# A change to a kernel

A Trainium2 kernel in Tile. Each change is traced through the code before it is run; then its result is given, and at the end why.

## The inputs

From the reference program:

~~~python
D_MODEL = 1024
BATCH = 1
SEQ = 128
DEPTH = 1
DEC_BATCH = 1
DEC_SEQ = 2048
PAST_LEN = 128
GRID_W = 64
MIX_WIDTH = D_MODEL
A_WIDTH = MIX_WIDTH // 2
B_WIDTH = MIX_WIDTH - A_WIDTH
HEAD_DIM = 64
A_HEADS = A_WIDTH // HEAD_DIM
DECAY_LORA = 64
ICLR_LORA = 64
IN_WIDTH = 4 * A_WIDTH + 4 * B_WIDTH
IN_SPLITS = tuple(int(s) for s in np.cumsum([A_WIDTH] * 4 + [B_WIDTH] * 3))
NORM_EPS = 1e-6
GN_EPS = 64e-5
kernel_name = "bidir_rwkv7_shortconv_hybrid_dit_step"
_drawn_inputs = setup_inputs
def setup_inputs(seed: int = 0) -> dict:
    key = jax.random.key(seed)
    ks = jax.random.split(key, 32)
    f32 = jnp.float32
    L = DEPTH
    def nrm(k, shape, s):
        return jax.random.normal(k, shape, f32) * s
    return {
        "x_prompt": nrm(ks[0], (BATCH, SEQ, D_MODEL), 1.0),
        "x_sample": nrm(ks[1], (DEC_BATCH, DEC_SEQ, D_MODEL), 1.0),
        "c": nrm(ks[2], (DEC_BATCH, D_MODEL), 1.0),
        "state_wkv": nrm(ks[3], (DEC_BATCH, DEPTH, 2, A_HEADS, HEAD_DIM, HEAD_DIM), 0.5),
        "c_ctx": nrm(ks[4], (D_MODEL,), 1.0),
        "w_ada": nrm(ks[5], (L, D_MODEL, 3 * D_MODEL), 0.5 * D_MODEL ** -0.5),
        "b_ada": nrm(ks[6], (L, 3 * D_MODEL), 0.02),
        "norm_g": 1.0 + nrm(ks[7], (L, D_MODEL), 0.02),
        "w_in": nrm(ks[8], (L, D_MODEL, IN_WIDTH), D_MODEL ** -0.5),
        "shift_mu": jax.random.uniform(ks[9], (L, 3, A_WIDTH), f32),
        "decay_w0": jax.random.uniform(ks[10], (L, 2, A_WIDTH), f32, -4.0, 1.0),
        "decay_down": nrm(ks[11], (L, 2, D_MODEL, DECAY_LORA), D_MODEL ** -0.5),
        "decay_up": nrm(ks[12], (L, 2, DECAY_LORA, A_WIDTH), 0.5 * DECAY_LORA ** -0.5),
        "iclr_bias": nrm(ks[13], (L, 2, A_WIDTH), 0.5),
        "iclr_down": nrm(ks[14], (L, 2, D_MODEL, ICLR_LORA), D_MODEL ** -0.5),
        "iclr_up": nrm(ks[15], (L, 2, ICLR_LORA, A_WIDTH), 0.5 * ICLR_LORA ** -0.5),
        "kk_scale": 0.85 + nrm(ks[16], (L, A_WIDTH), 0.05),
        "ka_scale": 1.0 + nrm(ks[17], (L, A_WIDTH), 0.05),
        "bonus_rk": nrm(ks[18], (L, A_WIDTH), 0.1),
        "gn_w": 1.0 + nrm(ks[19], (L, A_WIDTH), 0.02),
        "gn_b": nrm(ks[20], (L, A_WIDTH), 0.02),
        "conv_w": nrm(ks[21], (L, 3, B_WIDTH), 3.0 ** -0.5),
        "w_out": nrm(ks[22], (L, MIX_WIDTH, D_MODEL), MIX_WIDTH ** -0.5),
        "final_g": 1.0 + nrm(ks[23], (D_MODEL,), 0.02),
    }
def setup_inputs(seed=0):
    import zlib
    import numpy as np
    out = dict(_drawn_inputs(seed))
    spreads = {}
    factors = {'state_wkv': 8.0, 'gn_w': 8.0, 'gn_b': 8.0, 'final_g': 2.904}
    for name, (base, spread) in spreads.items():
        noise = np.random.default_rng([zlib.crc32(name.encode()), seed]).standard_normal(out[name].shape)
        drawn = base * np.exp(spread * noise) if base else spread * noise
        out[name] = __import__('jax').numpy.asarray(drawn.astype(out[name].dtype))
    for name, factor in factors.items():
        out[name] = (out[name] * factor).astype(out[name].dtype)
    return out
~~~

## The kernel

This version passes the check below. Parts that the changes do not touch are left out, as marked.

~~~python
import numpy as np
from contextlib import ExitStack
import concourse.bass as bass
from concourse import mybir
from concourse.masks import make_identity
F32 = mybir.dt.float32
F32R = mybir.dt.float32r
BF16 = mybir.dt.bfloat16
AF = mybir.ActivationFunctionType
ALU = mybir.AluOpType
PSUM = bass.MemoryType.PSUM
DRAM = bass.MemoryType.DRAM
# ... lines 13 to 22 left out
OPS = dict(al0=0, rh0=1, ka0=2, be0=3, be1=0, ka1=1, rh1=2, al1=3)
class Ctx:
    pass
class Pool:
    def __init__(self, K, name, side, bufs=1, space=None):
        kw = dict(space=space) if space else {}
# ... lines 29 to 32 left out
def phase1(K):
    nc, tc, A, S = K.nc, K.tc, K.A, K.S
    V, G, P, T = nc.vector, nc.gpsimd, nc.scalar, nc.tensor
# ... lines 36 to 47 left out
    nc.sync.dma_start(vec[:], A["vec"])
    ones = tp.tile([128, 128], F32, tag="pv", name="ones", bufs=1)
    nc.sync.dma_start(ones[:], A["cst"][:, 0:128])
# ... lines 51 to 62 left out
    def ts(o, i, s1, s2=None, o0=ALU.mult, o1=ALU.add, eng=V):
        if s2 is None:
# ... lines 65 to 79 left out
    def load_up():
        raw = ta_.tile([128, 2, 2, 512], F32, tag="x", name="upraw", bufs=1)
        for h in range(2):
            nc.sync.dma_start(raw[h * 64:h * 64 + 64], A["wup"].rearrange("n (d p) c -> p n d c", d=2))
# ... lines 84 to 91 left out
    def load_w(cb):
        w = wp.tile([128, 2, 8, 128], F32R, tag="w", name=f"w{cb}_{K.u()}", bufs=4)
# ... lines 94 to 96 left out
        raw = wp.tile([128, 8, 128], F32, tag="wr", name=f"wr{cb}_{K.u()}", bufs=2)
        nc.sync.dma_start(raw[:], A["win"][cb])
        P.copy(w[:, 0], raw[:])
# ... lines 100 to 103 left out
    def make_h(j, x):
        t0, n = BLK[j]
        xt, rt = x
# ... lines 107 to 109 left out
        for k in range(8):
            if k == 4:
                yield
            gs, sh = gsh[k // 4]
            for a, b, s in segs:
                c = slice(a, b)
                V.scalar_tensor_tensor(xt[:, k, c], xt[:, k, c], gs[:, k % 4, s:s + 1], rt[:, c], ALU.mult, ALU.mult)
                P.activation(hh[:, 0, k, c], xt[:, k, c], AF.Identity, bias=sh[:, k % 4, s:s + 1])
                V.scalar_tensor_tensor(hh[:, 1, k, c], xt[:, k, c], sh[:, k % 4, s:s + 1], hh[:, 0, k, c].bitcast(F32), ALU.add, ALU.subtract)
        yield
    def dense(w, hh, n, nm):
        ps = pmm.tile([128, 384], F32, tag="mm", name=f"mm{nm}_{K.u()}")
# ... lines 122 to 135 left out
    def load_x(j, pool=ta_, tag="x"):
        t0, n = BLK[j]
        xt = pool.tile([128, 8, 384], F32, tag=tag, name=f"x{j}")
        nc.sync.dma_start(xt[:, :, :n], A["xt"].rearrange("(k p) t -> p k t", p=128)[:, :, t0:t0 + n])
        return xt
    scp = cp.tile([128, 8, 32], F32, name="scp")
    G.memset(scp[:], 0.0)
    V.tensor_copy(scp[:, :, 0:2], sc[:])
    sel = cp.tile([128, 2], F32, name="sel")
    nc.sync.dma_start(sel[:], A["cst"][:, 512:514])
    def mod_rows(ps, wt, ks):
        for i, k in enumerate(ks):
            q = 32 * (k % 4)
            T.matmul(ps[q:q + 32, :], scp[:, k, :], wt[:, i, :], start=k < 4, stop=k >= 4)
    def parts_of(t_, n, nm, eng):
        hi = ta_.tile([128, 384], F32R, tag="hsh", name=f"hsh{nm}", bufs=1)
        lo = ta_.tile([128, 384], F32R, tag="vt", name=f"hsl{nm}", bufs=1)
        P.copy(hi[:, :n], t_[:, :n])
        eng.tensor_tensor(lo[:, :n], t_[:, :n], hi[:, :n].bitcast(F32), ALU.subtract)
        return hi, lo
    def part_sum(o, t_, n, nm, eng=G):
        hi, lo = parts_of(t_, n, nm, eng)
# ... lines 158 to 161 left out
    def norm(j, xt, eng=G):
# ... lines 163 to 165 left out
        for k in range(1, 8):
            sq = ta_.tile([128, 384], F32, tag="t", name=f"sqx{j}_{k}", bufs=2)
# ... lines 168 to 170 left out
        rt = ta_.tile([128, 384], F32, tag="kk", name=f"rt{j}", bufs=1)
        P.activation(rt[:, :n], ps[:, :n], AF.Sqrt, bias=eps[:], scale=1.0 / 1024)
        for c in range(0, n, 128):
            V.reciprocal(rt[:, c:c + 128], rt[:, c:c + 128])
        return xt, rt
# ... lines 176 to 181 left out
    def first_products(ws, ks):
        n = BLK[0][1]
        if ks[0] == 0:
            psf.extend(pmm.tile([128, 384], F32, tag="mm", name=f"mmf{i}_{K.u()}") for i in range(len(ws)))
# ... lines 186 to 188 left out
    for i, b in enumerate((0, 2, 1, 3)):
        pr = pmm.tile([128, 512], F32, tag="mm", name=f"psrow{b}")
        for k2 in range(2):
            wt = hsl[i][:, k2 * 4:k2 * 4 + 4] if i < 3 else hsl[k2 + 1][:, 8:12]
            nc.sync.dma_start(wt, A["wada"][b][:, k2 * 4:k2 * 4 + 4])
# ... lines 194 to 201 left out
        rows = tp.tile([128, 512], F32, tag="pv", name=f"modrow{b}", bufs=1)
        V.tensor_copy(rows[:], pr[:])
# ... lines 204 to 206 left out
        for cb in range(4):
            T.matmul(psm[hf][:, b // 2 * 4 + cb, :], rows[:, cb * 128:(cb + 1) * 128], sel[:], start=True, stop=True)
        if b >= 2:
            gs = cp.tile([128, 4, 2], F32, name=f"gs{hf}")
            sh = cp.tile([128, 4, 2], F32, name=f"sh{hf}")
            ad = lambda v: vec[:, v + hf * 4:v + hf * 4 + 4].unsqueeze(2).broadcast_to((128, 4, 2))
            V.tensor_tensor(sh[:], psm[hf][:, 0:4, :], ad(V_BSH), ALU.add)
            V.tensor_tensor(gs[:], psm[hf][:, 4:8, :], ad(V_BSC), ALU.add)
            V.scalar_tensor_tensor(gs[:], gs[:], 1.0, ad(V_NG), ALU.add, ALU.mult)
            gsh.append((gs, sh))
        if i == 0:
            xb[0] = norm(0, x0, V)
        if i == 1:
            h0 = make_h(0, xb[0])
            next(h0)
            xb[1] = norm(1, x1, V)
            first_products(wlora, range(4))
    next(h0)
# ... lines 225 to 229 left out
    for t_ in rawl:
        G.memset(t_[:, :, 0:1], 0.0)
        G.memset(t_[:, :, 65:66], 0.0)
    for t_ in rawc:
        G.memset(t_[:, 0:1], 0.0)
        G.memset(t_[:, 129:130], 0.0)
    NPP = 1
    pp = [[ca.tile([128, 6, 65], F32, name=f"pp{d}_{i}") for i in range(NPP)] for d in range(2)]
    for d in range(2):
        for t_ in pp[d]:
            G.memset(t_[:, :, 64 * d:64 * d + 1], 1.0)
    carry = cp.tile([128, 2, 3, 64], F32, name="vcarry")
    cnt = dict(raw=0, rawc=0, pp=0)
# ... lines 243 to 248 left out
    def shifted(ps, j, mi, g, nm, bufs=2):
# ... lines 250 to 253 left out
        P.copy(rp[:, :R, 1:65], ps[:, lo:n].rearrange("p (r c) -> p r c", c=64))
        q1 = tp.tile([128, 384], F32, tag="q1", name=f"q1{nm}_{K.u()}", bufs=2)
        P.activation(q1[:, :n], ps[:, :n], AF.Identity, scale=dcol(D_MU1 + mi * 4 + g))
        s = tp.tile([128, 384], F32, tag="sh", name=f"sh{nm}_{K.u()}", bufs=2)
        G.tensor_tensor(s[:, lo:n].rearrange("p (r c) -> p r c", c=64), rp[:, :R, 0:64], rp[:, :R, 2:66], ALU.add)
        if lo:
            rc = rot(rawc, "rawc")
            P.copy(rc[:, 1:129], ps[:, 0:128])
            V.tensor_tensor(s[:, 0:128], rc[:, 0:128], rc[:, 2:130], ALU.add)
        o = ta_.tile([128, 384], F32, tag=f"o{nm}", name=f"o{nm}_{K.u()}", bufs=bufs)
        V.scalar_tensor_tensor(o[:, :n], s[:, :n], dcol(D_MUH + mi * 4 + g), q1[:, :n], ALU.mult, ALU.add)
        return o
    def spill(name, g, j, t_, nm):
        t0, n = BLK[j]
        dst = S[f"ops{name[2]}"][OPS[name]] if name in OPS else S[name]
        nc.sync.dma_start(dst[g * 128:(g + 1) * 128, t0:t0 + n], t_[:, :n])
    def groupA(g, j, ws, hh, lw, pre):
        t0, n = BLK[j]
        nch = n // 64
        tl = lambda tag, b=1: (tp if tag == "sg" else ta_).tile([128, 384], F32, tag=tag, name=f"{tag}_{g}_{j}_{K.u()}", bufs=b)
# ... lines 274 to 278 left out
        pss = part_sum(onr, sq, n, f"s{g}_{j}")
# ... lines 280 to 288 left out
        for d in range(2):
            cs = slice(g * 128, g * 128 + 128)
            def lup(which):
                ps = pmm.tile([128, 384], F32, tag="mm", name=f"up{which}_{K.u()}")
# ... lines 293 to 331 left out
            kds.append(kd)
# ... lines 333 to 335 left out
        psb = part_sum(onr, bs, n, f"b{g}_{j}")
        vS = shifted(dense(wv, hh, n, "v"), j, 2, g, "v", 1)
        psv = pax.tile([128, 3, 128], F32, tag="ax", name=f"psv{g}_{j}")
        for i in range(n // 128):
            T.transpose(psv[:, i, :], vS[:, i * 128:(i + 1) * 128], idt[:])
        vt = ta_.tile([128, 3, 128], F32, tag="vt", name=f"vt{g}_{j}", bufs=1)
        c0 = 1 if lat_off(j) else 0
        if c0:
            P.copy(vt[:, 0], psv[:, 0])
        heads = lambda x: x[:, c0:n // 128].rearrange("p i (h c) -> p i h c", h=2)
        m = n // 128 - c0
        mn = ta_.tile([128, 3, 2], F32, tag="vmean", name=f"vmean{g}_{j}", bufs=1)
        V.tensor_reduce(mn[:, :m], heads(psv), mybir.AxisListType.X, ALU.add)
        V.scalar_tensor_tensor(heads(vt), mn[:, :m].unsqueeze(3).broadcast_to((128, m, 2, 64)), -1.0 / 64, heads(psv), ALU.mult, ALU.add)
        nc.sync.dma_start(S["vt"][t0:t0 + n, g * 128:(g + 1) * 128].rearrange("(a p) c -> p a c", p=128), vt[:, :n // 128])
        psg = dense(wg, hh, n, "g")
        tg = tl("sg", 2)
        P.activation(tg[:, :n], psg[:, :n], AF.Tanh, scale=0.5)
        sg = tg
        V.scalar_tensor_tensor(sg[:, :n], tg[:, :n], 1.0, psg[:, :n], ALU.add, ALU.mult)
        spill("sg", g, j, sg, "sg")
        q = tl("sp", 4)
        V.tensor_tensor(q[:, :n], psb[:, :n], vS[:, :n], ALU.mult)
        V.scalar_tensor_tensor(q[:, :n], q[:, :n], dcol(D_GBH + g), sg[:, :n], ALU.add, ALU.mult)
        spill("q", g, j, q, "q")
    def groupB(g, j, ws, hh):
# ... lines 362 to 364 left out
        tl = lambda tag, b=1: tp.tile([128, 384], F32, tag=tag, name=f"{tag}_{g}_{j}_{K.u()}", bufs=b)
# ... lines 366 to 369 left out
        P.copy(ct[:, :n], psc[:, :n])
# ... lines 371 to 379 left out
        else:
            pv = tp.tile([128, 8, 64], F32, tag="pv", name=f"pv{g}_{j}", bufs=1)
            V.tensor_tensor(pv[:, 2:2 + R, :], r3(ct[:, lo:n]), r3(psu[:, lo:n]), ALU.mult)
        psg = dense(wg, hh, n, "gb")
        tg = tl("sg", 2)
        P.activation(tg[:, :n], psg[:, :n], AF.Tanh, scale=0.5)
        sg = tg
        V.scalar_tensor_tensor(sg[:, :n], tg[:, :n], 1.0, psg[:, :n], ALU.add, ALU.mult)
# ... lines 388 to 394 left out
        if not vert:
# ... lines 396 to 399 left out
            V.tensor_tensor(o[:, :n], o[:, :n], sg[:, :n], ALU.mult)
# ... lines 401 to 403 left out
        bsv = tp.tile([128, 7, 64], F32, tag="bsv", name=f"bsv{g}_{j}", bufs=1)
        V.tensor_tensor(bsv[:, 1:1 + R, :], r3(sg[:, lo:n]), r3(psb[:, lo:n]), ALU.mult)
        if lo:
            V.tensor_tensor(o[:, 0:128], o[:, 0:128], sg[:, 0:128], ALU.mult)
            V.tensor_tensor(yb[:, 0:128], o[:, 0:128], psb[:, 0:128], ALU.mult)
            nc.sync.dma_start(S["mixT"][512 + g * 128:640 + g * 128, 0:128], yb[:, 0:128])
        gi = g - 2
        first = j == 0
        last = j == 5
        if first:
            V.memset(pv[:, 1, :], 0.0)
            r0 = 2
        else:
            cr = carry[:, gi]
# ... lines 418 to 422 left out
        ov = tp.tile([128, 7, 64], F32, tag="ob", name=f"ov{g}_{j}", bufs=1)
# ... lines 424 to 430 left out
        else:
            V.tensor_copy(carry[:, gi, 0:2, :], pv[:, R:R + 2, :])
            V.tensor_copy(carry[:, gi, 2, :], bsv[:, R, :])
# ... lines 434 to 436 left out
    def gate_rows():
        for b in range(2):
            pr = pmm.tile([128, 512], F32, tag="mm", name=f"psgr{b}")
            for k2 in range(4):
                wt = wp.tile([128, 2, 512], F32, tag="wr", name=f"wgate{b}{k2}", bufs=2)
                nc.sync.dma_start(wt[:], A["wada"][4 + b][:, k2 * 2:k2 * 2 + 2])
                mod_rows(pr, wt, (k2 * 2, k2 * 2 + 1))
                yield
            rows = tp.tile([128, 512], F32, tag="pv", name=f"gaterow{b}", bufs=1)
            P.copy(rows[:], pr[:])
            pg = pmm.tile([2, 512], F32, tag="mm", name=f"psgate{b}")
            T.matmul(pg[:], sel[:], rows[:], start=True, stop=True)
            gr = tp.tile([2, 512], F32, tag="pv", name=f"gate{b}", bufs=1)
            nc.sync.dma_start(gr[:], A["bgate"][:, b * 512:(b + 1) * 512].broadcast_to((2, 512)))
# ... lines 451 to 453 left out
    def run(gen):
        for _ in gen:
            pass
    def lora_down(j, wd, wi, pre):
        n = BLK[j][1]
        nm = j % 2
        lw = [ta_.tile([128, 384], F32R, tag=f"lw{i}_{nm}", name=f"lw{i}_{j}") for i in range(4)]
        for which, (w, fn) in enumerate(((wd, AF.Tanh), (wi, AF.Copy))):
            ps = pre[which] if pre else dense(w, hs[j], n, f"l{which}")
            f = ta_.tile([128, 384], F32, tag="sq", name=f"lf{which}_{j}", bufs=1)
            P.activation(f[:, :n], ps[:, :n], fn)
            for d in range(2):
                a, b = slice(d * 64, d * 64 + 64), slice(64 - d * 64, 128 - d * 64)
                t_ = lw[which * 2 + d]
                V.tensor_copy(t_[a, :n], f[a, :n])
                V.tensor_tensor(t_[b, :n], f[a, :n], t_[a, :n].bitcast(F32), ALU.subtract)
        return lw
    for t3, js in enumerate(THIRD):
# ... lines 472 to 474 left out
        for j in js:
            if j not in hs:
                if t3 == 0:
                    pre[0] = psf[2:]
                    ws = ws0 + [load_w(cb) for cb in (8, 12)]
                    nc.sync.dma_start(smask[:], A["cst"][:, 128:512])
# ... lines 481 to 484 left out
        for g in range(4):
            if t3 or g:
                ws = [load_w(cb + g) for cb in (4, 0, 8, 12)]
            for j in js:
                groupA(g, j, ws, hs[j], lws[j], pre.pop(j, None))
# ... lines 490 to 494 left out
        for g in range(4):
            ws = [load_w(cb + g) for cb in (20, 24, 28, 16)]
            for j in js:
                groupB(g, j, ws, hs[j])
                for _ in range(4 if t3 == 2 else 1):
                    next(early, None)
# ... lines 501 to 504 left out
        for _ in early:
# ... lines 506 to 508 left out
def layout(I):
# ... lines 510 to 515 left out
    win = np.ascontiguousarray(w.reshape(8, 128, 34, 128).transpose(2, 1, 0, 3))
    wup = np.stack([f("decay_up")[0].reshape(128, 512), f("iclr_up")[0].reshape(128, 512)])
    wada = np.ascontiguousarray(f("w_ada")[0].reshape(8, 128, 6, 512).transpose(2, 1, 0, 3))
    b = f("b_ada")[0]
    rows = [f("shift_mu")[0].reshape(-1), f("decay_w0")[0].reshape(-1), f("iclr_bias")[0].reshape(-1), f("kk_scale")[0],
            f("ka_scale")[0], f("bonus_rk")[0], f("gn_w")[0], f("gn_b")[0], f("conv_w")[0].reshape(-1), f("norm_g")[0],
            b[:1024], b[1024:2048], f("c")[0], f("c_ctx")]
    vec = np.ascontiguousarray(np.concatenate(rows).reshape(NV, 128).T)
    cst = np.zeros((128, 519), np.float32)
    cst[:64, :64] = 1
    cst[64:, 64:128] = 1
    for s in range(2):
        cst[s::32, 512 + s] = 1
        cst[np.arange(128) // 32 % 2 == s, 514 + s] = 1
    odd = np.arange(128) // 16 % 2
    cst[:, 516], cst[:, 517], cst[:, 518] = 1 - odd, odd, odd - 1
    cst[:, 128:512] = (np.arange(384) % 64 != 0).astype(np.float32)
    return dict(x=x, xt=xt, win=win, wup=wup, wada=wada, vec=vec, cst=cst)
SCR = {}
for _d in range(2):
    SCR[f"ops{_d}"] = (4, 512, NT)
# ... lines 537 to 546 stand in the diff
    D = nc.sync.dma_start
    MF, MG, ME = (0, 1), (0, 1), (2, 3)
    B = Ctx()
    O = Ctx()
    O.scaled = None
    def setup_first():
        O.r0 = Pool(K, "p2r0", "right")
        O.rI = Pool(K, "p2rI", "right")
        O.r1 = Pool(K, "p2r1", "right")
        O.pm = Pool(K, "p2m", "right", 2, PSUM)
        B.msk = O.r0.tile([128, 4, 128], F32, name="msk")
        B.mkg = O.r0.tile([128, 2, 128], F32, name="mkg")
        for i, j in enumerate((0, 2, 4, 5)):
            D(B.msk[:, i], A["msk"][:, j, 0:128])
        for i, j in enumerate((1, 3)):
            D(B.mkg[:, i], A["msk"][:, j, 64:192])
        B.I2 = O.r0.tile([128, 64], F32, name="I2")
        D(B.I2[:], A["i2"])
        B.idt = O.r0.tile([128, 128], F32, name="idt2")
        D(B.idt[:], A["idt"])
        B.hm = O.r0.tile([128, 2], F32, name="hm")
        D(B.hm[:], A["cst"][:, 514:516])
        B.ph = O.r0.tile([128, 3], F32, name="ph")
        D(B.ph[:], A["cst"][:, 516:519])
        B.slots = []
        for i in range(2):
            new_slot(O.r0)
        B.rr = ring(O.r1, 2, [128, 5, 8, 64], "rr", presetR)
    def new_slot(pool):
        i = len(B.slots)
        B.slots.append([tuple(pool.tile([128, 8, w], F32, tag=f"{n}{i}{d}", name=f"{n}{i}{d}", bufs=1) for n, w in (("F", 128), ("GA", 128), ("Q", 64))) for d in range(2)])
    def spare(i, name, dt):
        tags = ["F10", "GA10", "F11", "GA11", "F00", "F01", "GA00", "GA01"]
        if i >= 8:
            return O.rI.tile([128, 1024], dt, tag="ab", name=name, bufs=2)
        return O.r0.tile([128, 1024], dt, tag=tags[i], name=name, bufs=1)
    def setup_rest():
        O.l0 = Pool(K, "p2l0", "left")
        O.l1 = Pool(K, "p2l1", "left")
        O.p2 = Pool(K, "p2s", "left", 2, PSUM)
        O.pS = Pool(K, "p2S", "left", 4, PSUM)
        O.r2 = Pool(K, "p2r2", "right")
        new_slot(O.r2)
        cp = O.l0
        vec = cp.tile([128, 4], F32, name="vec2")
        D(vec[:], A["vec"][:, V_GW:V_GW + 4])
        B.gwh = cp.tile([128, 4], F32, name="gwh")
        V.tensor_scalar(B.gwh[:], vec[:], 0.5, None, ALU.mult)
        B.geps = cp.tile([128, 1], F32, name="geps")
        V.memset(B.geps[:], 64e-5)
# ... lines 597 to 604 stand in the diff
    def ring(pool, n, shape, name, init=None):
        l = [pool.tile(shape, F32, name=f"{name}{i}") for i in range(n)]
# ... lines 607 to 616 stand in the diff
            if k in ON_DVE:
                V.tensor_scalar(dst, src, -1.0, None, ALU.mult)
            else:
                P.activation(dst, src, AF.Copy, scale=-1.0)
        else:
            (V.tensor_copy if k in ON_DVE else P.copy)(dst, src)
    def zero(t_):
        G.memset(t_[:], 0.0)
    i2b = lambda n: B.I2[:].unsqueeze(1).broadcast_to((128, n, 64))
    def presetR(t_):
        V.tensor_copy(t_[:, 4], i2b(8))
    def presetS(t_):
        for hd in range(2):
            V.tensor_copy(t_[0:64, 0, hd], B.I2[0:64].unsqueeze(1).broadcast_to((64, 8, 64)))
    def tl(shape, tag, b, pool=None, dt=F32):
        return (pool or O.l0).tile(shape, dt, tag=tag, name=f"{tag}_{K.u()}", bufs=b)
    stages = []
    for p in range(4):
        for b in range(4):
            stages.append([(0, [(p, 2 + 8 * b + u) for u in range(8)], b), (1, [(p, 2 + 8 * (3 - b) + u) for u in range(8)], 3 - b)])
    stages.insert(15, [(d, [(u // 2, u % 2) for u in range(8)], None) for d in range(2)])
    def load(dst, d, k, units, part):
        a, b = part.start, part.stop
        p, c0 = units[0]
        n = len(units)
        src = S[f"ops{d}"][k]
        if p == units[-1][0]:
            D(dst[part], src[p * 128 + a:p * 128 + b, c0 * 64:(c0 + n) * 64].rearrange("p (u t) -> p u t", t=64))
        else:
            src = src[p * 128:(p + n // 2) * 128, 0:128].rearrange("(g p) t -> p g t", p=128)[part]
            for u in range(2):
                D(dst[part].rearrange("p (g u) t -> p u g t", u=2)[:, u], src[:, :, u * 64:u * 64 + 64])
    def load_v(dst, units):
        if units[0][0] == units[-1][0]:
            p, c0 = units[0]
            D(dst.rearrange("t u h v -> t u (h v)"), S["vt"][c0 * 64:(c0 + 8) * 64, p * 128:(p + 1) * 128].rearrange("(u t) c -> t u c", t=64))
        else:
            for u in range(2):
                D(dst.rearrange("t (g u) h v -> t u g (h v)", u=2)[:, u], S["vt"][u * 64:u * 64 + 64, :].rearrange("t (g c) -> t g c", g=4))
    H0, H1, FULL = slice(0, 64), slice(64, 128), slice(0, 128)
    def load_stk(t_, g, k):
        p, c0 = g.units[0]
        src = S[f"ops{g.d}"][k]
        if p == g.units[-1][0]:
            D(t_[0:64, 1].rearrange("c h u t -> c h (u t)"), src[p * 128:p * 128 + 128, c0 * 64:(c0 + 8) * 64].rearrange("(h c) t -> c h t", h=2))
            return
        for i in range(4):
            D(t_[0:64, 1, :, 2 * i:2 * i + 2].rearrange("c h u t -> c h (u t)"), src[i * 128:i * 128 + 128, c0 * 64:(c0 + 2) * 64].rearrange("(h c) t -> c h t", h=2))
    def half(g, n):
        h = n if g.d == 0 else 1 - n
        return slice(h * 4, h * 4 + 4)
    def partL(s, gis=(0, 1)):
        if s not in sts:
            sts[s] = Ctx()
            sts[s].g = []
        st = sts[s]
        for gi in gis:
            d, units, blk = stages[s][gi]
            g = Ctx()
            st.g.append(g)
            g.d, g.units, g.blk = d, units, blk
            g.rr = B.rr()
            if blk is None:
                for k in range(4):
                    load(g.rr[:, k], d, k, units, FULL)
            else:
                p, c0 = units[0]
# ... lines 684 to 695 stand in the diff
                        for e, er in enumerate((H0, H1)):
                            u = 2 * a + e
                            T.matmul(dst(h, a, er), w[hr_, u, :], x(hr_, u), start=True, stop=True)
            def banks(nm):
                return [O.pm.tile([128, 4, 128], F32, tag="m", name=f"ps{nm}{s}_{gi}_{h}") for h in range(2)]
            def transposes():
                ps = banks("Q")
                tiles(lambda h, a, er: ps[h][er, a, 0:64], rr[:, 3], lambda hr_, u: rr[hr_, 4, u, :])
                for h in range(2):
                    copy("q", g.Q[:, h * 4:h * 4 + 4], ps[h][:, :, 0:64])
            def product(dst, w, x, mask, nm, c0):
                ps = banks(nm)
                tiles(lambda h, a, er: ps[h][er, a, :].rearrange("p (a b) -> p a b", b=64), w, lambda hr_, u: x[hr_, :, u, :])
                for h in range(2):
                    if c0:
                        copy("f", dst[:, h * 4:h * 4 + 4, 0:c0], ps[h][:, :, 0:c0])
                    V.tensor_tensor(dst[:, h * 4:h * 4 + 4, c0:], ps[h][:, :, c0:], mask[:, c0:].unsqueeze(1).broadcast_to((128, 4, 128 - c0)), ALU.mult)
            def blocks():
# ... lines 714 to 724 stand in the diff
        zt = st.zt = tl([128, 16, 32], "zt", 2, O.rI)
        zf = zt[:].rearrange("p a b -> p (a b)")
        tmp = tl([128, 512], "ztmp", 1, O.rI)
        dg = tl([128, 16], "dgp", 1, O.rI)
        G.memset(zt[:], 0.0)
        G.tensor_copy(zf[:, 0:512:34], B.ph[:, 0:1].broadcast_to((128, 16)))
        G.tensor_copy(dg[:], ab[:].rearrange("p j i -> p (j i)")[:, 1:1024:66])
        G.tensor_scalar(zf[:, 1:512:34], dg[:], B.ph[:, 2:3], B.ph[:, 1:2], ALU.mult, ALU.add)
        tv = tmp[:].rearrange("p (j m) -> p j m", m=16)
        G.tensor_tensor(tv, ab[:, :, 0:32:2], dg[:].unsqueeze(1).broadcast_to((128, 32, 16)), ALU.mult)
        G.tensor_tensor(ab[:, :, 1:32:2], ab[:, :, 1:32:2], tv, ALU.subtract)
        for m in range(15):
            j, kn, n = 2 * m, m + 1, 30 - 2 * m
            tv = tmp[:, :kn * 2 * n].rearrange("p (q r i) -> p q r i", r=2, i=n)
            G.tensor_tensor(tv, ab[:, j:j + 2, j + 2:32].unsqueeze(1).broadcast_to((128, kn, 2, n)),
                            zt[:, :kn, j:j + 2].unsqueeze(3).broadcast_to((128, kn, 2, n)), ALU.mult)
# ... lines 741 to 765 stand in the diff
            tc.add_manual_dep(r.ins, O.scaled.name, mybir.DependencyInfo(mybir.DependencyClass.NoSync, mybir.DependencyReason.DATA), reason="order")
        V.transpose(zd[:], zr[:])
# ... lines 768 to 774 stand in the diff
                T.matmul(pu[r1, u, :], st.g[u // 8].GA[r0, u % 8, 96:128], zr[r0, u, :], start=True, stop=True)
        for r0, r1 in rows:
            copy("u", B.bu[r1], pu[r1])
        yield
        pw = O.p2.tile([128, 16, 32], F32, tag="s", name=f"psW{s}")
        for u in range(16):
            for r0, r1 in rows:
                T.matmul(pw[r0, u, :], B.bu[r1, u, :], zd[r1, u, :], start=True, stop=True)
        for r0, r1 in rows:
            copy("n", zb[r0, :, 32:64], pw[r0], True)
        yield
    def partB(s, st):
        for gi, g in enumerate(st.g):
            pool, tag = (O.pm, "m") if gi and s < NST - 3 else (O.p2, "s")
            px = [pool.tile([128, 4, 128], F32, tag=tag, name=f"psX{s}_{gi}_{e}") for e in range(2)]
            for a in range(4):
                for e, er in enumerate((H0, H1)):
                    for hd, hr_ in enumerate((H0, H1)):
# ... lines 793 to 799 stand in the diff
                for gi, g in enumerate(st.g):
                    us = half(g, n)
                    k = (h2 if g.d == 0 else 1 - h2) * 2
                    pe = O.p2.tile([128, 2, 2, 128], F32, tag="s", name=f"psE{s}_{gi}_{n}{h2}")
                    for i in range(2):
                        for hd in range(2):
                            for b, r in enumerate((H0, H1)):
                                T.matmul(pe[r, i, hd, :].rearrange("p (b t) -> p b t", b=2), g.lt[:, b, hd, us.start + k + i], g.rt[:, :, hd, us.start + k + i], start=True, stop=True)
                    V.tensor_tensor(g.E[n][:, k:k + 2].rearrange("p a b c -> p (a b) c"), pe[:].rearrange("p a b c -> p (a b) c"),
                                    B.msk[:, ME[g.d]].unsqueeze(1).broadcast_to((128, 4, 128)), ALU.mult)
                yield
    ynew = {}
    sts = {}
    held = {}
    pend = []
    def partS(s, st, nxt):
        sp = {}
        for i in range(8):
            for gi, g in enumerate(st.g):
                d = g.d
                ctx = g.blk is None
                u = i % 4 * 2 + i // 4 if ctx else i
                u = u if d == 0 else 7 - u
                p, c = g.units[u]
                if ctx:
                    first = c == (0 if d == 0 else 1)
                    lastc = not first
                else:
                    first = c == (2 if d == 0 else 33)
                    lastc = c == (33 if d == 0 else 2)
                sv = g.sv
                n, k = (u // 4 if d == 0 else 1 - u // 4), u % 4
# ... lines 832 to 847 stand in the diff
                    for r in (H0, H1):
# ... lines 849 to 855 stand in the diff
                            held[gi] = tl([64, 2, 64], "held", 2)
                            dst = held[gi][:]
                        else:
                            dst = nxt.g[gi].sv[0:64, 0 if d == 0 else 7]
                    else:
                        dst = sv[0:64, u + (1 if d == 0 else -1)]
                    r = V.tensor_tensor(dst, sp[gi][0:64, q], B.pc[0:64, d, 2 * p:2 * p + 2, c:c + 1].broadcast_to((64, 2, 64)), ALU.mult)
                    O.scaled = r.ins
                    if ctx and lastc:
                        D(S["nst"][:, d, 2 * p:2 * p + 2, :], so[:])
                if i % 4 == 3:
                    outputs(g.units[0][0], g.blk, m, sp[gi])
            yield
# ... lines 869 to 875 stand in the diff
        if m in there:
            V.tensor_tensor(y[r], src, y[r], ALU.add)
        else:
            copy("o", y[r], src)
        there.append(m)
        if len(there) == 4:
            ynew.pop((p, blk))
            pend.append(finish(p, blk, y))
    def finish(p, blk, y):
        t0 = NCTX + 512 * blk if blk is not None else 0
        sg = tl([128, 512], "sg", 1)
        if blk is None:
            parts = [(pp_, slice(pp_ * 128, pp_ * 128 + 128)) for pp_ in range(4)]
        else:
            parts = [(p, slice(0, 512))]
        def fetch(nm, t_):
            if blk is None:
                D(t_[:].rearrange("p (g t) -> p g t", t=128), S[nm][:, 0:128].rearrange("(g p) t -> p g t", p=128))
            else:
                D(t_[:], S[nm][p * 128:(p + 1) * 128, t0:t0 + 512])
        fetch("sg", sg)
        heads = lambda x: x.rearrange("p q (h v) -> p (q h) v", h=2)
        per_head = lambda x: x[:].unsqueeze(2).broadcast_to((128, 8, 64))
        if blk is None:
            mn = tl([128, 8], "ymn", 1)
            V.tensor_reduce(mn[:], heads(y[:]), mybir.AxisListType.X, ALU.add)
            V.scalar_tensor_tensor(heads(y[:]), per_head(mn), -1.0 / 64, heads(y[:]), ALU.mult, ALU.add)
        w = tl([128, 4, 128], "w", 1)
        P.activation(w[:], y[:], AF.Square)
# ... lines 905 to 910 stand in the diff
        V.tensor_tensor(heads(y[:]), heads(y[:]), per_head(ss), ALU.mult)
        q = tl([128, 512], "w", 1)
        fetch("q", q)
        yield
        pt = O.p2.tile([128, 512], F32, tag="s", name=f"psT{K.u()}")
        idm = B.idt[:]
        for i in range(4):
            if blk is None:
                dst = pt[:, i * 128:i * 128 + 128]
            else:
# ... lines 921 to 927 stand in the diff
        V.tensor_tensor(o[:], o[:], q[:], ALU.add)
        if blk is None:
            D(S["mixT"][0:512, 0:128].rearrange("(g p) t -> p g t", p=128), o[:].rearrange("p (g t) -> p g t", t=128))
        else:
            D(S["mixT"][p * 128:(p + 1) * 128, t0:t0 + 512], o[:])
        K.mixed[blk] = K.mixed.get(blk, 0) + 1
        yield
    K.mixed = {}
    def first(s):
        partL(s)
        yield from partM(s, sts[s])
        partI(s, sts[s])
    def early():
        setup_first()
        for s in range(2):
            yield from first(s)
# ... lines 944 to 958 stand in the diff
            if s == NST - 3:
# ... lines 960 to 966 stand in the diff
                O.r1.close()
                K.weights()
                tail = K.ahead()
            own, bb = bb, partB(s + 1, nxt) if nxt else iter(())
            gens = dict(b=own, B=bb, W=partW(s + 1, nxt) if nxt else iter(()), U=partU(s + 1, nxt) if nxt else iter(()),
                        M=partM(s + LA, sts[s + LA]) if s + LA < NST else iter(()))
            if s == NST - 1:
                run(own)
                O.l1.close()
                run(tail)
                tail = K.tail()
            if s >= NST - 2:
# ... lines 979 to 994 stand in the diff
            for _ in f:
                pass
        for p in (O.pS, O.p2):
            p.close()
        K.rest(tail)
        for p in (O.l0, O.rI, O.r0):
            p.close()
    K.early, K.main, K.spare = early, main, spare
def layout2(I):
    f = lambda n: np.asarray(I[n], np.float32)
    st0 = np.ascontiguousarray(f("state_wkv")[0, 0].transpose(3, 0, 1, 2))
    r = np.arange(64)
    one = np.ones((64, 64), np.float32)
    m = np.ones((128, 6, 192), np.float32)
    row, col = r[:, None], r[None, :]
    for i, c in enumerate([col < row, col >= row, col <= row, col > row]):
        b = np.concatenate([one, c.astype(np.float32)], 1)
        m[:64, i, :128], m[64:, i, :128] = b, b
    for i in (1, 3):
        m[:, i, 128:160] = (np.arange(128) % 64 < 32)[:, None]
# ... lines 1015 to 1018 left out
    return dict(st0=st0, msk=m, i2=i2, idt=np.eye(128, dtype=np.float32))
SCR2 = dict(nst=(64, 2, 8, 64))
def phase3(K):
    nc, tc, A, S = K.nc, K.tc, K.A, K.S
    V, G, P, T = nc.vector, nc.gpsimd, nc.scalar, nc.tensor
    D = nc.sync.dma_start
    O = Ctx()
# ... lines 1026 to 1030 left out
    def load_k(k, hi, lo, eng):
        raw = O.r.tile([128, 1024], F32, tag="raw", name=f"woraw{k}", bufs=2)
        D(raw[:], A["wout"][k * 128:(k + 1) * 128, :])
        P.copy(hi[:], raw[:])
        eng.tensor_tensor(lo[:], raw[:], hi[:].bitcast(F32), ALU.subtract)
        wk[k] = (hi, lo)
    def load_m(pool, i, ks, b):
        t0 = i * 128
        a = "c" if ks is CONV else "a"
        mx = O.r.tile([128, 4, 128], F32, tag="raw", name=f"mx{a}{i}", bufs=2)
        D(mx[:], S["mixT"].rearrange("(k p) t -> p k t", p=128)[:, ks[0]:ks[0] + 4, t0:t0 + 128])
        mh = pool.tile([128, 4, 128], F32R, tag=f"mh{a}", name=f"mh{a}{i}", bufs=b)
        ml = pool.tile([128, 4, 128], F32R, tag=f"ml{a}", name=f"ml{a}{i}", bufs=b)
        P.copy(mh[:], mx[:])
        V.tensor_tensor(ml[:], mx[:], mh[:].bitcast(F32), ALU.subtract)
        return mh, ml
    def products(ps, ms, cs, ks, start, stop):
        mh, ml = ms
        for n, k in enumerate(ks):
# ... lines 1050 to 1053 left out
    HALF = [slice(0, 512), slice(512, 1024)]
    def weights():
        O.r = Pool(K, "p3r", "right")
        O.pr = Pool(K, "p3pr", "right", 2, PSUM)
        O.pu = O.pr
# ... lines 1059 to 1061 left out
    def ahead():
        for i in AHEAD:
# ... lines 1064 to 1066 left out
            for h in range(2):
                ps = O.pr.tile([128, 512], F32, tag="u", name=f"psa{i}_{h}")
                products(ps, ms, HALF[h], CONV, True, True)
                P.copy(z0[i][:, HALF[h]], ps[:])
                yield
    def tail():
        O.l = Pool(K, "p3l", "left")
        for k in ATT:
            load_k(k, *[K.spare((8, 9, 4, 5, 0, 1, 2, 3)[k * 2 + n], f"wo{a}{k}", F32R) for n, a in enumerate("hl")], G)
        gb = O.l.tile([128, 2, 1024], F32, name="gb")
        for s in range(2):
            D(gb[:, s], S["gate"][s:s + 1, :].broadcast_to((128, 1024)))
        fg = O.l.tile([128, 1024], F32, name="fg")
        D(fg[:], A["fg"].broadcast_to((128, 1024)))
        eps = O.l.tile([128, 1], F32, name="eps3")
        V.memset(eps[:], 1e-6)
        yield
        def tl(shape, tag, i, dt=F32, b=2):
            return O.l.tile(shape, dt, tag=tag, name=f"{tag}{i}", bufs=b)
        for i in TILES:
# ... lines 1087 to 1091 left out
            D(xt[:], A["x"][t0:t0 + 128, :])
# ... lines 1093 to 1097 left out
            for n, cs in enumerate(HALF):
                ps = O.pu.tile([128, 512], F32, tag="u", name=f"psu{i}_{cs.start}")
# ... lines 1100 to 1107 left out
                (V if last else G).tensor_tensor(z[:, cs], z[:, cs], xt[:, cs], ALU.add)
# ... lines 1109 to 1112 left out
            for cs in HALF if last else [slice(0, 1024)]:
                V.scalar_tensor_tensor(z[:, cs], z[:, cs], ss[:, 0:1], fg[:, cs], ALU.mult, ALU.mult)
                D(S["y"][t0:t0 + 128, cs], z[:, cs])
            yield
    def rest(gen):
        O.pl = Pool(K, "p3pl", "left", 6, PSUM)
        O.pu = O.pl
        for _ in gen:
# ... lines 1121 to 1124 left out
def layout3(I):
    f = lambda n: np.asarray(I[n], np.float32)
    return dict(wout=np.ascontiguousarray(f("w_out")[0]), bgate=np.ascontiguousarray(f("b_ada")[:, 2048:]),
                fg=np.ascontiguousarray(f("final_g")[None]))
def build(nc, tc, A, outs):
    K = Ctx()
    K.nc, K.tc, K.A = nc, tc, A
# ... lines 1132 to 1136 left out
    K.S = dict(outs)
# ... lines 1138 to 1145 left out
def kernel(**inputs):
# ... lines 1147 to 1149 left out
    L = {**layout(inputs), **layout2(inputs), **layout3(inputs)}
    nc = _bacc.Bacc("TRN2", target_bir_lowering=False, num_devices=1)
    arrays = {f"in_{k}": v for k, v in L.items()}
    A = {k: nc.dram_tensor(f"in_{k}", v.shape, F32, kind="ExternalInput").ap() for k, v in L.items()}
    outs = {"y": nc.dram_tensor("out_y", (NT, 1024), F32, kind="ExternalOutput").ap(),
            "nst": nc.dram_tensor("out_nst", (64, 2, 8, 64), F32, kind="ExternalOutput").ap()}
    with _tile.TileContext(nc, schedule_with_timeline_sim=True) as tc:
        build(nc, tc, A, outs)
    r = _run(nc, [arrays], core_ids=[0]).results[0]
    y, s = r["out_y"], r["out_nst"]
    return (y[None, :NCTX].copy(), y[None, NCTX:].copy(), np.ascontiguousarray(s.transpose(1, 2, 3, 0))[None, None])
~~~

## The check

Each version is built for the chip and then run in the instruction-level simulator with its race detector on. The run must end, and the outputs must be finite and agree with the reference within bounds. A version can fail by a data race, a semaphore race, a deadlock, NaN or inf, wrong values, a read of memory that it has not written, or a refusal by the build. The simulator fills memory that was never written with NaN and refuses most reads of bytes that still belong to an earlier tile. Tile gives a tile its slot at its first write; tiles of one tag take their slots in the order in which the code first writes them, while other ready work may be reordered; a deadlock over slots is found when the kernel is built.

## Change 1, to the kernel above

~~~diff
--- before.py
+++ after.py
@@ -537,10 +537,11 @@
     SCR[f"pc{_d}"] = (512, 34)
 SCR.update(vt=(NT, 512), sg=(512, NT), q=(512, NT), mixT=(1024, NT))
 NST = 17
-MORD = ("F", "GD", "Q")
+MORD = (("GD", 0), ("Q", 0), ("GD", 1), ("F", 0), ("Q", 1), ("F", 1))
 ON_DVE = ""
 LA = 3
-ORDER = ("bM", "bMW", "UUMW", "UMWl", "MBI", "BM", "B", "Br")
+ORDER = ("WbMUf", "WbMbMf", "fMUIlwf", "MfMr", "Bff", "Bfm", "ffZf", "Bf")
+LAST = ("bUf", "bbWwf", "fWUf", "f", "Bff", "Bfm", "ffZf", "Bf")
 def phase2(K):
     nc, tc, A, S = K.nc, K.tc, K.A, K.S
     V, G, P, T = nc.vector, nc.gpsimd, nc.scalar, nc.tensor
@@ -597,8 +598,9 @@
         B.pc = cp.tile([64, 2, 8, 34], F32, name="pc")
         for d in range(2):
             D(B.pc[:, d], S[f"pc{d}"].rearrange("(e c) n -> c e n", c=64))
-        B.lt = ring(O.l1, 2, [128, 2, 2, 8, 64], "stl", presetS)
-        B.rt = ring(O.l1, 2, [128, 2, 2, 8, 64], "str", presetS)
+        B.fs = ring(O.l1, 2, [128, 2, 2, 8, 64], "stf", presetS)
+        B.gs = ring(O.l1, 2, [128, 2, 2, 8, 64], "stg", presetS)
+        B.gs2 = ring(O.r2, 2, [128, 2, 2, 8, 64], "sth", presetS)
         B.bu = O.l1.tile([128, 16, 32], F32, name="bu")
         B.zb = O.l1.tile([128, 16, 64], F32, name="zb")
         zero(B.zb)
@@ -607,10 +609,10 @@
         if init:
             for t_ in l:
                 init(t_)
-        st = [0]
         def get():
-            st[0] += 1
-            return l[(st[0] - 1) % n]
+            l.append(l.pop(0))
+            return l[-1]
+        get.tiles = l
         return get
     def copy(k, dst, src, negate=False):
         if negate:
@@ -684,12 +686,12 @@
                 src = S[f"ops{d}"][:, p * 128:(p + 1) * 128, c0 * 64:(c0 + 8) * 64]
                 D(g.rr[:, 0:4].rearrange("p k u t -> p k (u t)"), src.rearrange("k p t -> p k t"))
     def partM(s, st):
-        st.dg = tl([128, 16, 32], "dg", 2, O.rI)
+        st.dg = tl([128, 16, 32], "dg", 1, O.rI)
         for gi, g in enumerate(st.g):
-            d = g.d
-            rr = g.rr
             g.F, g.GA, q = B.slots[s % LA][gi]
             g.Q = q[:]
+        def pieces(gi, g):
+            d, rr = g.d, g.rr
             def tiles(dst, w, x):
                 for a in range(4):
                     for h, hr_ in enumerate((H0, H1)):
@@ -714,11 +716,12 @@
                 V.scalar_tensor_tensor(st.dg[:, gi * 8:gi * 8 + 8], g.GA[:, :, 96:128], B.hm[:, 1:2], g.GA[:, :, 64:96], ALU.mult, ALU.add)
             F = lambda: product(g.F, rr[:, 0], rr[:, 4:1:-2], B.msk[:, MF[d]], "F", 64)
             GA = lambda: product(g.GA, rr[:, 3], rr[:, 1::-1], B.mkg[:, MG[d]], "G", 0)
-            ops = dict(Q=transposes, F=F, G=GA, D=blocks)
-            for piece in MORD:
-                for c in piece:
-                    ops[c]()
-                yield
+            return dict(Q=transposes, F=F, G=GA, D=blocks)
+        ops = [pieces(gi, g) for gi, g in enumerate(st.g)]
+        for piece, gi in MORD:
+            for c in piece:
+                ops[gi][c]()
+            yield
     def partI(s, st):
         ab = tl([128, 32, 32], "ab", 2, O.rI)
         V.transpose(ab[:].rearrange("p j i -> p i j"), st.dg[:].rearrange("p u i -> p i u").unsqueeze(2).broadcast_to((128, 32, 2, 16)))
@@ -741,25 +744,40 @@
             for r in range(2):
                 G.tensor_tensor(zt[:, :kn, j + 2:32], zt[:, :kn, j + 2:32], tv[:, :, r], ALU.subtract)
     def partW(s, st):
+        stack = lambda t_, b, e: t_[64:128, b].rearrange("p h u t -> p (h u) t")[:, e::2]
         for g in st.g:
-            g.lt, g.rt = B.lt(), B.rt()
-            g.fs, g.gs = (g.lt, g.rt) if g.d == 0 else (g.rt, g.lt)
-            g.E = [tl([128, 4, 2, 128], "E", 4) for _ in range(2)]
-            load_stk(g.fs, g, 2)
+            g.fs, g.gs = B.fs(), (B.gs2 if s % 2 and s < NST - 3 else B.gs)()
+            g.lt, g.rt = (g.fs, g.gs) if g.d == 0 else (g.gs, g.fs)
             load_stk(g.gs, g, 1)
-            g.sv = tl([128, 8, 2, 64], "sv", 4)
-            load_v(g.sv[64:128], g.units)
-        yield
-        stack = lambda t_, b, e: t_[64:128, b].rearrange("p h u t -> p (h u) t")[:, e::2]
         for g in st.g:
             for e, er in enumerate((H0, H1)):
                 copy("g", stack(g.gs, 1, e), g.GA[er, :, 0:64])
                 copy("h", stack(g.gs, 0, e), g.Q[er])
             yield
-    def partU(s, st):
-        rows = [(slice(sl * 64, sl * 64 + 32), slice(sl * 64 + 32, sl * 64 + 64)) for sl in range(2)]
-        zr = tl([128, 16, 32], "zr", 1, O.l1)
-        zd = tl([128, 16, 32], "zd", 1, O.l1)
+    def partw(s, st):
+        for g in st.g:
+            load_stk(g.fs, g, 2)
+            g.E = [tl([128, 4, 2, 128], "E", 4) for _ in range(2)]
+            g.sv = tl([128, 8, 2, 64], "sv", 4)
+            load_v(g.sv[64:128], g.units)
+            d, (p, c) = g.d, g.units[0 if g.d == 0 else 7]
+            if g.blk is None or c != (2 if d == 0 else 33):
+                continue
+            x = g.sv[0:64, 0 if d == 0 else 7]
+            D(x, A["st0"][:, d, 2 * p:2 * p + 2, :])
+            g.init = x
+    def partm(s, st):
+        for g in st.g:
+            x = getattr(g, "init", None)
+            if x is not None:
+                mn = tl([64, 2], "mn", 2)
+                V.tensor_reduce(mn[:], x, mybir.AxisListType.X, ALU.add)
+                V.tensor_scalar(mn[:], mn[:], -1.0 / 64, None, ALU.mult)
+                V.tensor_tensor(x, x, mn[:].unsqueeze(2).broadcast_to((64, 2, 64)), ALU.add)
+    rows = [(slice(sl * 64, sl * 64 + 32), slice(sl * 64 + 32, sl * 64 + 64)) for sl in range(2)]
+    def partZ(s, st):
+        zr = st.zr = tl([128, 16, 32], "zr", 1, O.l1)
+        zd = st.zd = tl([128, 16, 32], "zd", 1, O.l1)
         zb = B.zb
         r = V.transpose(zr[:].rearrange("p u (q h) -> p q h u", h=2), st.zt[:].rearrange("p q i -> p (q i)"))
         if O.scaled is not None:
@@ -768,7 +786,8 @@
         for r0, r1 in rows:
             copy("z", zb[r0, :, 0:32], zd[r0])
             copy("z", zb[r1, :, 32:64], zd[r1])
-        yield
+    def partU(s, st):
+        zr, zd, zb = st.zr, st.zd, B.zb
         pu = O.p2.tile([128, 16, 32], F32, tag="s", name=f"psU{s}")
         for u in range(16):
             for r0, r1 in rows:
@@ -793,7 +812,7 @@
                         T.matmul(px[e][hr_, a, :], B.zb[er, gi * 8 + hd * 4 + a, :], g.F[er, hd * 4 + a, :], start=True, stop=True)
             for e in range(2):
                 for hd, hr_ in enumerate((H0, H1)):
-                    copy("x" if hd else "y", g.fs[64:128, :, hd, e::2], px[e][hr_].rearrange("p a (b t) -> p b a t", b=2), True)
+                    copy("x", g.fs[64:128, :, hd, e::2], px[e][hr_].rearrange("p a (b t) -> p b a t", b=2), True)
             yield
         for n in range(2):
             for h2 in range(2):
@@ -832,16 +851,8 @@
                 m, q = (u % 2, u // 2) if ctx else (u // 4, u % 4)
                 if i == 0 and not ctx and gi in held:
                     G.tensor_copy(sv[0:64, u], held.pop(gi)[:])
-                if first:
-                    if ctx:
-                        G.memset(sv[0:64, u], 0.0)
-                    else:
-                        x = sv[0:64, u]
-                        D(x, A["st0"][:, d, 2 * p:2 * p + 2, :])
-                        mn = tl([64, 2], "mn", 2)
-                        V.tensor_reduce(mn[:], x, mybir.AxisListType.X, ALU.add)
-                        V.tensor_scalar(mn[:], mn[:], -1.0 / 64, None, ALU.mult)
-                        V.tensor_tensor(x, x, mn[:].unsqueeze(2).broadcast_to((64, 2, 64)), ALU.add)
+                if first and ctx:
+                    G.memset(sv[0:64, u], 0.0)
                 if i % 4 == 0:
                     sp[gi] = O.pS.tile([128, 4, 2, 64], F32, tag="S", name=f"psS{s}_{gi}_{i}")
                 for hd in range(2):
@@ -849,7 +860,7 @@
                         T.matmul(sp[gi][r, q, hd, :], g.E[n][:, k, hd, r], sv[:, u, hd, :], start=True, stop=True)
                 if not (lastc and not ctx):
                     if ctx and lastc:
-                        so = tl([64, 2, 64], "so", 2)
+                        so = tl([64, 2, 64], "so", 1)
                         dst = so[:]
                     elif (not ctx) and i == 7:
                         if nxt.g[gi].blk is None:
@@ -869,7 +880,7 @@
     def outputs(p, blk, m, ps):
         y, there = ynew.setdefault((p, blk), (None, []))
         if y is None:
-            y = tl([128, 4, 128], "y", 5)
+            y = tl([128, 4, 128], "y", 4)
             ynew[p, blk] = y, there
         r = slice(m * 64, m * 64 + 64)
         src = ps[64:128].rearrange("p q h v -> p q (h v)")
@@ -905,6 +916,7 @@
         yield
         ss = tl([128, 8], "yss", 2)
         V.tensor_reduce(ss[:], heads(w[:]), mybir.AxisListType.X, ALU.add)
+        yield
         P.activation(ss[:], ss[:], AF.Sqrt, bias=B.geps[:], scale=1.0 / 64)
         yield
         V.reciprocal(ss[:], ss[:])
@@ -921,7 +933,7 @@
                 dst = pt[:].rearrange("p (m q t) -> p m q t", m=2, q=4)[:, :, i]
             for r in (H0, H1):
                 T.matmul(dst[r], y[:, i, r], idm if blk is None else idm.rearrange("p (m t) -> p m t", m=2), start=True, stop=True)
-        o = tl([128, 512], "yo", 1)
+        o = sg
         for g_, cs in parts:
             V.scalar_tensor_tensor(o[:, cs], pt[:, cs], B.gwh[:, g_:g_ + 1], sg[:, cs], ALU.mult, ALU.mult)
         yield
@@ -944,15 +956,19 @@
     def main():
         setup_rest()
         run = lambda gen: [None for _ in gen]
+        partZ(0, sts[0])
         run(partW(0, sts[0]))
+        partw(0, sts[0])
+        partm(0, sts[0])
         run(first(2))
         partL(LA)
         run(partU(0, sts[0]))
         bb = partB(0, sts[0])
-        for _ in range(4):
+        for _ in range(3):
             next(bb)
+        partZ(1, sts[1])
         tail = iter(())
-        order = tc.manual_schedule(engines={mybir.EngineType.PE})
+        order = tc.manual_schedule(engines={mybir.EngineType.PE, mybir.EngineType.DVE, mybir.EngineType.Activation})
         for s in range(NST):
             if s == 0:
                 order.__enter__()
@@ -960,7 +976,7 @@
                 order.__exit__(None, None, None)
             st = sts.pop(s)
             nxt = sts.get(s + 1)
-            todo = [pend.pop(0) for _ in range(len(pend) if s > NST - 4 else min(1, len(pend)))]
+            todo = [pend.pop(0) for _ in range(len(pend))]
             if s == NST - 3:
                 O.pm.close()
                 O.r2.close()
@@ -979,16 +995,23 @@
                 for f in todo:
                     run(f)
             for i, _ in enumerate(partS(s, st, nxt)):
-                for f in todo[:1] if s < NST - 3 else todo:
-                    next(f, None)
                 next(tail, None)
-                for c in ORDER[i]:
+                for c in (ORDER if s < NST - 3 else LAST)[i]:
                     if c in gens:
                         next(gens[c], None)
                     elif c in "lr" and s + LA + 1 < NST:
                         partL(s + LA + 1, ("lr".index(c),))
                     elif c == "I" and s + LA < NST:
                         partI(s + LA, sts[s + LA])
+                    elif c == "w" and nxt:
+                        partw(s + 1, nxt)
+                    elif c == "m" and nxt:
+                        partm(s + 1, nxt)
+                    elif c == "Z" and s + 2 < NST:
+                        partZ(s + 2, sts[s + 2])
+                    elif c == "f":
+                        while todo and next(todo[0], 1):
+                            todo.pop(0)
             for f in todo:
                 run(f)
         for f in pend:
~~~

### Trace

1. Hunks in order.
 - (a) `MORD` becomes six (piece, gi) pairs, `ORDER` gets new letters, and `LAST` is added.
 - (b) Rings `B.lt`/`B.rt` become `B.fs`/`B.gs` in `O.l1`, plus `B.gs2` in `O.r2`.
 - (c) `get` rotates a list.
 - (d) `partM`: `dg` goes from 2 bufs to 1, and `pieces` is a closure per gi.
 - (e) `partW` is split into `partW` and `partw`; `partm` takes over the mean of the initial state.
 - (f) `partU` is split into `partZ` and `partU`.
 - (g) `partB`: copy key "y" becomes "x".
 - (h) `partS` loses its `st0` load; `so` 2→1, `y` 5→4.
 - (i) `finish`: one more yield, and `o = sg`.
 - (j) `main`: prologue, manual order on three engines, whole `pend` taken, new letters dispatched.

2. Ring. `l.append(l.pop(0)); return l[-1]` gives tile 0, 1, 0, 1, the old sequence. Each stage takes two tiles, so g0 always has tile 0 and g1 tile 1. `get.tiles` has no printed user.

3. Does `partM` still read `rr` before it is reloaded? M letters per loop: i=0 one, i=1 two, i=2 one, i=3 two, six in all. Pieces GD0; Q0, GD1; F0; Q1, F1. "l" stands after the fourth, when every g0 piece is emitted, and reloads rr tile 0. "r" ends i=3, after F1. "I" follows the fourth piece, and both D blocks are in the first three, so `st.dg` is complete. `pieces(gi, g)` binds its own gi, d and rr, so no late binding.

4. `dg` with one buffer: dg(s+3) is first written at loop s, i=0; dg(s+2) had its reader, the transpose in `partI`, in loop s-1 at i=2. The prologue runs whole `first(s)` sequences, so the lifetimes do not overlap.

5. Slots. M(s+3) writes slot s%3. Stage s read its GA and Q in W(s) and U(s), and its F in B(s), all in loop s-1 (i=0..2 and i=4,5). Loop 0: stage 3 writes slot 0 after `run(partW(0...))`, `run(partU(0...))` and three steps of `bb`, which include both X steps. That is safe.

6. Are the stacked operands overwritten early? `partB` has six yields: X0, X1, then four E steps. Three run ahead (prologue, or "B" at i=4,5,7); three "b" steps are at i=0, 1, 1. `B.fs` has only two tiles: fs(s+1) is loaded by "w" at i=2, after the last b. `gs` is written by "W" already at i=0, before b. The closing line is `(B.gs2 if s % 2 and s < NST - 3 else B.gs)`: loop 0 writes gs2 while stage 0 reads gs; loop 13 writes gs for stage 14 while stage 13 reads gs2. Loop 14: stages 14 and 15 both use gs, but `LAST` puts "bb" before "W". Loop 15 is the same for stage 16.

7. Two W steps finish both copies; the first loads both `gs`. `g.fs` is set in W, before w. The lower half 0 of each ring comes from `presetS`, also for gs2.

8. E availability. Non-ctx: S0, S1 need E(0,0); S2, S3 need E(0,1); S4 on need E(1,·). Ctx stage 15: i=1 has u=2, so k=2, E(0,1), emitted after S0; i=2 has u=4, E(1,0), and i=3 E(1,1), both emitted after S1. Mirrored for d=1. Each is written before its read. New E tiles are first written at i=7, after S7's reads.

9. Z. zt has two buffers: I(s+3) in loop s needs the slot of zt(s+1), read by Z(s+1) in loop s-1. Before loop 0, Z(0) precedes `first(2)` and Z(1) precedes I(3). zr/zd have one buffer: Z(s+2) at i=6 follows both U(s+1) steps (i=0, 2). zb: Z(s+2) overwrites zb[r0, :, 0:32] and zb[r1, :, 32:64]; X(s+1) read them at i=4,5. The prologue puts Z(1) after X0 and X1 of stage 0. At s=14, Z(16) runs; at s=16 no Z touches the closed `O.l1`, and `run(own)` precedes the close.

10. Initial state. The old test held for c=2, d=0 and c=33, d=1. `partw` tests units[0] or units[7]: b=0 gives 2..9 and 26..33, so c=2 and c=33. The load goes to sv column 0 or 7, the one S0 reads. Does the previous stage's i=7 write into it? There lastc holds (c=33 or 2), so `if not (lastc and not ctx)` skips it. `partm` at i=5 follows w at i=2. `nxt.g[gi].sv` exists by i=7. sv has four buffers: stages s and s+1 only.

11. `y` with four. b=0 creates blk 0 and 3, b=1 blk 1 and 2: four. b=2 completes 2 and 1, finished within loop b=3; b=3 completes 3 and 0, finished in the next loop while two new ones appear at i=3: four again. Loop 15: blk 0 and 3 live, 1 and 2 from `pend`, plus the ctx tile would be five, but `if s >= NST - 2` runs `todo` before `partS`, leaving three.

12. "f": a yield returns None, which stops the while; exhaustion returns 1, pops, and steps the next. Finishes are therefore strictly serial, which tags `sg` and `w` with one buffer need. `w` is read by the reduce before `q` takes its slot. `o = sg` is elementwise in place over identical ranges, then read by the DMA; sg has no later reader. `so`: V write, then DMA out, short-lived.

13. PSUM: pm 2, p2 2, pS 4, eight banks. X1 of stage 14 uses p2, since 14 < 14 is false, and `O.pm` closes afterwards.

14. Space in bytes per partition, small tiles padded to 32.
 - r0: 2048+1024+256+512+64+40960 = 44864.
 - rI: 8192+2048+4096+2048+64 = 16448.
 - r1: 20480.
 - r2: 20480+16384 = 36864. Right: 118656.
 - l0: 96+2176 constants, E 16384, sv 16384, held 1024, so 512, mn 64, y 8192, sg 2048, w 2048, yss/ymn 96 = 49024.
 - l1: fs 16384, gs 16384, bu 2048, zb 4096, zr 2048, zd 2048 = 43008. Left: 92032.
 - Total 210688. The Trainium skill's SBUF page gives about 208 KiB usable on trn2; about 2,100 bytes remain. The close fit rests on no other pool being open, and the lines that would show one are left out.

15. r2 closes at loop 14. Last gs2 readers are stage 13's E steps in loop 13, i≤1; slot 2's last user is stage 14 in loop 13. Nothing later names either.

16. Manual order on DVE and Activation. Every wait found above points to an instruction emitted earlier: slots, RAW, and the `O.scaled` edge, which Z adds towards an earlier scale. An order equal to the emitted one has no cycle. The moved ops keep their engines; no GpSimd op gained a PSUM operand. "x" and "y" both go to `P` since `ON_DVE` is empty.

17. Weighing. No failure was found. The riskiest new access is W(s+1) writing the `gs` stack while stage s still has E products to issue; it closes by `B.gs2 if s % 2 and s < NST - 3` and by "bbW" in `LAST`. The remaining doubt is the about 2,100 bytes of space and the builder under the wider manual order. The forecast is a pass.

Verdict before the run: it passes the check (chance of passing: 85 in 100).

### Result

The version passed the check. It also gave the right result on a Trainium2 chip.

## Why change 1 passed

A near version produced NaN or inf:

~~~text
NonfiniteError: psS14_0_4_18050 has 4 nan elements, 0.048828125%
~~~

From that version to this one:

~~~diff
--- before.py
+++ after.py
@@ -542,4 +542,5 @@
 LA = 3
 ORDER = ("WbMUf", "WbMbMf", "fMUIlwf", "MfMr", "Bff", "Bfm", "ffZf", "Bf")
+LAST = ("bUf", "bbWwf", "fWUf", "f", "Bff", "Bfm", "ffZf", "Bf")
 def phase2(K):
     nc, tc, A, S = K.nc, K.tc, K.A, K.S
@@ -996,5 +997,5 @@
             for i, _ in enumerate(partS(s, st, nxt)):
                 next(tail, None)
-                for c in ORDER[i]:
+                for c in (ORDER if s < NST - 3 else LAST)[i]:
                     if c in gens:
                         next(gens[c], None)
~~~

The easiest place to break is the stacked operand ring in loop 14. `B.gs` has two tiles. The line `(B.gs2 if s % 2 and s < NST - 3 else B.gs)()` separates neighbouring stages only while `s < NST - 3`. Stage 14 takes `B.gs`, and stage 15 takes the same two tiles, since 15 < 14 is false. Three of stage 14's four E steps are still to come in that loop.

`LAST` starts "bUf", "bbWwf", so all three are emitted before `partW(15)` writes either tile. The near version used `ORDER` there. "WbMUf" and "WbMbMf" run W first, so E steps paired stage 14's `g.fs` with stage 15's `load_stk(g.gs, g, 1)` rows, transposes and GA blocks. Tile orders accesses as the code emits them, so it kept the wrong sequence without a race.

The message names `psS14_0_4`: stage 14, gi 0, the tile allocated at i=4. It reads `g.E[1]`, whose step is a late one. Mixing factors scaled for different blocks likely overflowed and became NaN in the product that `psS14_0_4` holds. The message gives neither that arithmetic nor the pair. The rule comes from the code: a ring of two tiles requires the last read to be emitted before the next write.

The trace in hindsight. The forecast was right. Step 6 decided it: it found that stages 14 and 15 share `B.gs` and closed this with "bb" before "W" in `LAST`, the place where the near version fails.

Steps 6 and 10 are false for loops 14 and 15, the two loops under `LAST` that have a next stage: "loaded by "w" at i=2" and "follows w at i=2". In `LAST`, w stands at i=1. It still follows "bb" and the first W step, and m is still at i=5, so both closures hold.

Step 14's sum recounts to 210688, leaving about 2,100 bytes; it rested on left-out lines about other pools. Step 16 covered the three-engine manual order without listing queues. The pass settles both doubts for this build, and the chip result agrees.

To carry over. When a change makes a stage's operand writes earlier and alternates rings to allow it, find the stages where the alternation stops. There, check in the emission order that the old stage's last read precedes the new stage's first write.
